# Two-layer encoder with pooling, dilated attention and gated convolutional MLP

A Trainium2 kernel in Tile, and a series of changes to it. Each change is traced through the code, then its result is given.

Each of the `DEPTH` layers projects 256 tokens on TensorE, with every fp32 operand split into a high and a low `F32R` part, then runs pooling, windowed attention, a residual projection and an MLP gated by a three-tap convolution. The `Weights` class loads raw fp32 weights by DMA and splits them on ScalarE and VectorE a few pieces ahead of the matmuls. In the MLP, `to_z` turns each token-major product through a DRAM tile into `zga`, `zg` or `zb`, and for each pair of 128-channel chunks `fetch_up`, `neighbours`, `activate`, `gate` and `keep_up` make two entries of `acts`, which `down` consumes. `PAIR_PLACES` fixes the place of each step in the hand-ordered stretch: `at_place` runs the `between` steps of a place by the end of its matmul step, and the `behind` steps after that, sorted by rank. Semaphore waits are generated from the tile accesses in the order in which the code makes them, so that order decides which value each reader gets.

## The inputs

The reference program's inputs, by name, type and shape:

~~~text
x: float32 [1, 256, 1024]
w_in: float32 [2, 1024, 7680]
w_pool: float32 [2, 4, 256, 256]
pool_scale: float32 [2, 1024]
w_a: float32 [2, 1024, 1024]
w_b: float32 [2, 512, 1024]
w_o: float32 [2, 1024, 1024]
norm1: float32 [2, 1024]
norm2: float32 [2, 1024]
w_up: float32 [2, 1024, 5632]
conv_w: float32 [2, 3, 2816]
conv_b: float32 [2, 2816]
w_down: float32 [2, 2816, 1024]
rel_bias: float32 [32, 12]
norm_f: float32 [1024]
~~~

## The kernel

This version passes the check below. Parts that the changes do not touch are left out, as marked.

~~~python
from contextlib import ExitStack
import numpy as np
import concourse.bass as bass
import concourse.tile as tile
from concourse import mybir
from concourse._compat import with_exitstack
from concourse.masks import make_identity
F32 = mybir.dt.float32
F32R = mybir.dt.float32r
AF = mybir.ActivationFunctionType
ALU = mybir.AluOpType
AX = mybir.AxisListType
P = 128
D = 1024
S = 256
DEPTH = 2
KD = D // P
HD = 128
HPG = 4
NG = 3
NH = HPG * NG
AW = NH * HD
DFF = 2816
NF = DFF // P
EPS = 1e-6
NEG = -(2.0**100)
WINDOWS = (2, 4, 8, 16)
PAD = 8
C_Q, C_K, C_V, C_GP, C_GA = 1024, 1024 + AW, 1024 + 2 * AW, 1024 + 3 * AW, 2048 + 3 * AW
NT = 5
WARM = ((P,) * 6, (P,))
POOLS = {("q", 1): (2, 2), ("k", 1): (0, 2)}
GROUPS = (("u", 1), ("u", 0), ("q", 0), ("k", 0), ("q", 2), ("k", 2), ("q", 1), ("k", 1))
NQ = NF // 4
MLP_GROUPS = (
    ("g", 0), ("a", 1), ("g", 1), ("a", 2), ("d", 0), ("g", 2), ("a", 3), ("g", 3), ("b", 20),
    ("a", 4), ("g", 4), ("d", 4), ("d", 8), ("d", 12), ("d", 16), ("d", 20),
)
PAIR_PLACES = (
    (11, 15), (14, 18), (19, 23), (23, 27), (31, 35), (35, 39), (40, 44), (44, 48), (51, 55), (56, 60),
    (53, 57),
)
HALVES = (slice(0, 512), slice(512, D))
SEGMENTS = (HALVES, (slice(0, 512), slice(512, 768), slice(768, D)))
def _buckets(rel):
    n = -rel
    ret = (n < 0).astype(np.int32) * 16
    n = np.abs(n)
    large = 8 + (np.log(np.maximum(n, 1) / 8) / np.log(1024 / 8) * 8).astype(np.int32)
    large = np.minimum(large, 15)
    return (ret + np.where(n < 8, n, large)).astype(np.int32)
def _bias_table():
    t = np.zeros((33, NT, 256), np.float32)
    delta = 127 - np.arange(255)
    for n, (e, dil) in enumerate(
        ((2 * delta, 1), (2 * delta + 1, 1), (2 * delta - 1, 1), (2 * delta, 4), (2 * delta, 16))
    ):
        valid = (e % dil == 0) & (np.abs(e) <= 64 * dil)
        b = _buckets(e)
        j = np.nonzero(valid)[0]
        t[b[j], n, j] = 1.0
        t[32, n, np.nonzero(~valid)[0]] = NEG
        t[32, n, 255] = NEG
    return t.reshape(33, NT * 256)
def _runs(n):
    t = _bias_table()[:32].reshape(32, NT, 256)[:, n]
    runs = []
    for b in range(32):
        places = np.nonzero(t[b])[0]
        if len(places):
            step = int(places[1] - places[0]) if len(places) > 1 else 1
            assert (np.diff(places) == step).all()
            runs.append((b, int(places[0]), len(places), step))
    return runs
def _edge_table():
    rows = []
    for w in WINDOWS:
        h = w // 2
        left = [w / (i + h) for i in range(h)]
        right = [w / (S - i + h) for i in range(S - h + 1, S)]
        rows.append(left + right + [1.0] * (16 - w + 1))
    return np.asarray(rows, np.float32).reshape(1, 64)
class Weights:
    RAW, BUFS, LOOK = 3, 5, 3
    def __init__(self, tc, pool, idle, small):
        self.tc, self.nc, self.pool, self.idle, self.small = tc, tc.nc, pool, idle, small
        self.loads, self.pieces = [], []
        self.n_loaded, self.n_split, self.n_got = 0, 0, 0
        self.raw, self.split = {}, {}
        self.live = set()
        self.behind, self.later = (), []
        self.last, self.rests = [None, None], {}
        self.between = []
        self.loads_behind = {}
        self.n_scaled, self.gains = 0, None
        self.by_hand, self.held_back = 0, []
    def add(self, src, shape, cuts, tag=None):
        n = len(self.loads)
        self.loads.append((src, shape, tag))
        return [(n, cut, c_shape) for cut, c_shape in cuts]
    def use(self, pieces, slots=()):
        slots = list(slots) + [None] * len(pieces)
        self.pieces += [p + (slot,) for p, slot in zip(pieces, slots)]
    def ahead(self, i):
        upto = min(n for n, *_ in self.pieces[i : i + 3])
        n = self.RAW
        while n and upto < len(self.loads):
            n -= self.loads[upto][2] is None
            upto += 1
        return upto
    def load(self, upto):
        while self.n_loaded < min(upto, len(self.loads)):
            src, shape, tag = self.loads[self.n_loaded]
            name = f"raw{self.n_loaded}"
            if tag is None:
                t = self.pool.tile([P, *shape], F32, tag="raw", bufs=self.RAW, name=name)
            elif tag == "gain":
                t = self.small.tile([P, *shape], F32, tag=tag, bufs=1, name=name)
            else:
                t = self.idle.tile([P, *shape], F32, tag=tag, name=name)
            held = self.loads_behind.get(self.n_loaded)
            with self.tc.issue_after(held.ins) if held and not self.by_hand else ExitStack():
                if isinstance(src, list):
                    for g, part in enumerate(src):
                        self.nc.sync.dma_start(out=t[:, :, 256 * g : 256 * g + 256], in_=part)
                else:
                    self.nc.sync.dma_start(out=t, in_=src)
            self.raw[self.n_loaded] = t
            self.n_loaded += 1
            if self.by_hand == 1:
                self.bring_back()
    def bring_back(self):
        while self.held_back:
            self.held_back.pop()()
    def load_by(self, n, first=None):
        src, shape, tag = self.loads[self.n_loaded]
        t = self.pool.tile([P, *shape], F32, tag="raw", bufs=self.RAW, name=f"raw{self.n_loaded}")
        self.raw[self.n_loaded] = t
        self.n_loaded += 1
        step = shape[0] // n
        for c in range(0, shape[0], step):
            queue = first if first and c == 0 else self.nc.sync
            queue.dma_start(out=t[:, c : c + step], in_=src[:, c : c + step])
            yield
    def queue_behind(self, insts, n, first=0):
        first = max(first, self.n_split)
        self.later = self.later[-3:] + [(insts, range(first, first + n))]
        self.behind = insts
    def _split(self, upto):
        nc = self.nc
        first = self.n_split
        while self.n_split < len(self.pieces):
            i = self.n_split
            n, cut, shape, slot = self.pieces[i]
            if i >= upto and (slot is None or i >= max(upto, first + 2) or i >= upto + 4 or i < 4):
                break
            if slot is None and len(self.live) == self.BUFS:
# ... lines 158 to 169 left out
    def run_between(self):
        while self.between:
            self.between.pop(0)()
    def open_next(self):
        nc, i = self.nc, self.n_split
        n, cut, shape, slot = self.pieces[i]
        if slot is None:
            self.live.add(i)
            h, l = (
                self.pool.tile([P, *shape], F32R, tag=tag, bufs=self.BUFS, name=f"{tag}{i}")
                for tag in ("wh", "wl")
            )
        else:
            tag, part, of = (*slot, 0, 1)[:3]
            if part == 0:
                self.shared = self.idle.tile([P, of, 2, *shape], F32R, tag=tag, name=f"{tag}{i}")
# ... lines 186 to 190 left out
            def make(n):
                if n == 0:
                    inst = nc.scalar.copy(out=h, in_=src)
                else:
                    inst = self.rests[i] = nc.vector.tensor_sub(out=l, in0=src, in1=h.bitcast(F32))
                self.last[n] = inst
                return inst
            return [(lambda: make(0), lambda: make(1))]
        def scaled(j):
            k = (i * shape[0] + j) % KD
            g = self.gains[:, k : k + 1]
            return (
                lambda: nc.scalar.activation(h[:, j], src[:, j], AF.Copy, scale=g),
                lambda: nc.vector.scalar_tensor_tensor(
                    out=l[:, j], in0=src[:, j], scalar=g, in1=h[:, j].bitcast(F32),
                    op0=ALU.mult, op1=ALU.subtract,
                ),
                lambda: nc.vector.tensor_scalar_mul(h[:, j], src[:, j], g),
            )
        return [scaled(j) for j in range(shape[0])]
    def get(self):
        i = self.n_got
        self.n_got += 1
        self._split(i + 1 + self.LOOK + (self.by_hand > 0))
        return i, self.split[i]
    def behind_rest(self, i):
        return self.tc.issue_after(self.rests[i].ins) if i in self.rests else ExitStack()
    def free(self, i):
        self.live.discard(i)
@with_exitstack
def encoder(ctx, tc, x, w_in, w_pool, pool_scale, w_a, w_b, w_o, norm1, norm2, w_up, conv_w,
            conv_b, w_down, rel_bias, norm_f, onehot, edges, out):
    nc = tc.nc
    const = ctx.enter_context(tc.tile_pool(name="const", bufs=1))
    wpool = ctx.enter_context(tc.tile_pool(name="weights", bufs=1))
    big = ctx.enter_context(tc.tile_pool(name="big", bufs=1))
    sm = ctx.enter_context(tc.tile_pool(name="small", bufs=2))
    acc = ctx.enter_context(tc.tile_pool(name="acc", bufs=4, space=bass.MemoryType.PSUM))
    mmp = ctx.enter_context(tc.tile_pool(name="mmp", bufs=4, space=bass.MemoryType.PSUM))
    dram = ctx.enter_context(tc.tile_pool(name="dram", bufs=1, space=bass.MemoryType.DRAM))
    W = Weights(tc, wpool, big, sm)
    def rows(w, r0, n=2, c0=0, width=1024, tag=None, pieces=2):
        src = w[r0 : r0 + n * P, c0 : c0 + width].rearrange("(k p) c -> p k c", p=P)
        h = n // pieces
        return W.add(
            src, (n, width), [((lambda t, j=j: t[:, j * h : (j + 1) * h, :]), (h, width)) for j in range(pieces)],
            tag,
        )
    def of_both(w, r0, c0):
        src = w[r0 : r0 + 512].rearrange("(k p) (g f) -> p k g f", p=P, g=2)[:, :, :, c0 : c0 + 256]
        return W.add(
            [src[:, :, g] for g in range(2)], (4, 512), [((lambda t, j=j: t[:, 2 * j : 2 * j + 2, :]), (2, 512)) for j in range(2)]
        )
    first_up = []
    for l in range(DEPTH):
# ... lines 246 to 253 left out
        for kind, n in GROUPS:
            c0 = {"u": 0, "q": C_Q, "k": C_K}[kind] + n * 512
            pieces = rows(w_in[l], 0, 4, c0, 512)
            if (kind, n) in POOLS:
                g, at = POOLS[kind, n]
                pieces[at:at] = W.add(
                    w_pool[l, g : g + 2].rearrange("g (k p) c -> p (g k) c", p=P), (4, 256),
                    [((lambda t: t), (4, 256))], "gain",
# ... lines 262 to 284 left out
    h = const.tile([P, 2, D], F32, name="h")
    xv = x[0].rearrange("(m t) d -> m t d", t=2)
    def gain(src):
        g = sm.tile([P, D], F32, tag="gain", bufs=1, name="gain")
        nc.sync.dma_start(out=g, in_=src.partition_broadcast(P))
        return g
    ident = const.tile([P, P], F32, name="ident")
    mhalf = const.tile([P, 1], F32, name="mhalf")
    gcol = const.tile([P, KD], F32, name="gcol")
    def begin():
        rows8 = sm.tile([KD, P], F32, tag="gain", bufs=1, name="grows")
        parts = [W.load_by(4, nc.scalar), W.load_by(4)]
        def part_of_x(queue, t, cc):
            queue.dma_start(out=h[:, t, cc], in_=xv[:, t, cc])
# ... lines 299 to 310 left out
        ps = mmp.tile([P, P], F32, tag="mm", name="warm_ps")
        warm(ps, ones, WARM[0])
        def gains():
            gp = mmp.tile([P, P], F32, tag="mm", name="gain_ps")
            nc.tensor.transpose(gp[:, 0:KD], rows8, ident[:KD, :KD])
            nc.vector.tensor_copy(gcol, gp[:, 0:KD])
        return gains, lambda widths: warm(ps, ones, widths)
    def warm(ps, a, widths):
        for n in widths:
            nc.tensor.matmul(ps[:, 0:n], a, a[:, 0:n], start=True, stop=True)
    prm = const.tile([P, DEPTH, 96], F32, name="prm")
    hps = const.tile([P, DEPTH, 8], F32, name="hps")
    edge = const.tile([P, 4, 16], F32, name="edge")
    def load_params():
        nc.sync.dma_start(out=edge.rearrange("p a b -> p (a b)"), in_=edges[0].partition_broadcast(P))
        rows = []
        for l in range(DEPTH):
            rowst = sm.tile([96, P], F32, tag="s", name="prow")
# ... lines 329 to 332 left out
        def turn(l):
            pt = mmp.tile([P, 512], F32, tag="mm", name="prm_ps")
            nc.tensor.transpose(pt[:, :96], rows[l], ident[:96, :96])
            nc.vector.tensor_copy(prm[:, l, :], pt[:, :96])
            nc.vector.tensor_scalar_mul(hps[:, l, :], prm[:, l, 88:96], 0.5)
        return turn
    bt = const.tile([P, HPG, NT * P], F32, name="bt")
    def build_bias():
        rbt = sm.tile([HPG, NG, 32], F32, tag="rb", bufs=1, name="rbt")
        fsb = big.tile([HPG, NT, 256], F32, tag="m2", name="fsb")
# ... lines 343 to 350 left out
        for n, g in ((0, 0), (1, 0), (3, 1), (4, 2)):
            for b, j, count, step in _runs(n):
                nc.gpsimd.tensor_copy(
                    fsb[:, n, j : j + (count - 1) * step + 1 : step],
                    rbt[:, g, b : b + 1].to_broadcast([HPG, count]),
                )
        nc.gpsimd.tensor_copy(fsb[:, 2, 64:192], fsb[:, 1, 65:193])
        fsb = fsb.rearrange("p a b -> p (a b)")
        yield
        fd = dram.tile([1, HPG * NT * 256], F32, name="fd")
# ... lines 361 to 366 left out
    def bias_of(t, hh):
        b = bt[:, hh]
        (pstep, pn), _ = b.ap
        blocks, first = (-2 * P, 4 * P - 1) if t == 0 else (-3 * P, 5 * P - 1)
        return bass.AP(b.tensor, b.offset + first, [[pstep, pn], [blocks, 2], [-1, 256]])
    class Norm:
        def __init__(self, fin, ahead=None):
            self.fin, self.ahead = fin, ahead
            self.xn = big.tile([P, 2, D], F32, tag="xn", name="xn")
            self.ss = [sm.tile([P, 4], F32, tag="ss", name="ss") for _ in range(2)]
        def add(self, t, n, cc, ps=None):
# ... lines 378 to 381 left out
            junk = sm.tile([P, 512], F32, tag="s", name="junk")
# ... lines 383 to 388 left out
            if n == 0:
                nc.gpsimd.tensor_scalar_add(ss[:, 3:4], ss[:, 0:1], EPS)
            else:
                nc.gpsimd.tensor_add(out=ss[:, 3:4], in0=ss[:, 3:4], in1=ss[:, n : n + 1])
            if cc.stop == D:
                r = sm.tile([P, 1], F32, tag="rstd", name="rstd")
                nc.gpsimd.tensor_tensor(out=r, in0=ss[:, 3:4], in1=mhalf, op=ALU.pow)
                return lambda: self.fin(t, r, self.xn[:, t, :])
            return None
    normed = {}
    def add_to_h(t, cc, ps):
        before = normed.get(0) if t else None
        with tc.issue_after(before.ins) if before else ExitStack():
            nc.vector.tensor_add(out=h[:, t, cc], in0=ps, in1=h[:, t, cc])
    def to_channels(x2, psum, g):
        tag = "acc" if psum is acc else "mm"
        def fin(t, r, xn):
# ... lines 406 to 411 left out
            for n in range(2):
                pt = psum.tile([P, 4, P], F32, tag=tag, name="xt_ps")
# ... lines 414 to 427 left out
    def store(t, r, xn):
        nc.vector.tensor_scalar_mul(xn[:, 0:512], xn[:, 0:512], r[:, 0:1])
        nc.sync.dma_start(out=ov[:, t, 0:512], in_=xn[:, 0:512])
        nc.scalar.mul(out=xn[:, 512:], in_=xn[:, 512:], mul=r[:, 0:1])
        nc.sync.dma_start(out=ov[:, t, 512:], in_=xn[:, 512:])
        yield
    class LastNorm(Norm):
        def add(self, t, n, cc, ps):
            if not (t and cc.stop == D):
                return super().add(t, n, cc, ps)
            ss = self.ss[t]
            junk = sm.tile([P, 512], F32, tag="s", name="junk")
# ... lines 440 to 442 left out
            r, r0, w, a = (
                sm.tile([P, 1], F32, tag=tag, name="rstd") for tag in ("rstd", "rz", "nm", "z")
            )
            nc.scalar.activation(r0, ss[:, n : n + 1], AF.Abs_reciprocal_sqrt, bias=ss[:, 3:4])
            nc.vector.tensor_scalar(a, ss[:, n : n + 1], ss[:, 3:4], -0.5, op0=ALU.add, op1=ALU.mult)
            nc.vector.scalar_tensor_tensor(
                out=w, in0=a, scalar=r0[:, 0:1], in1=r0, op0=ALU.mult, op1=ALU.mult
            )
            nc.vector.scalar_tensor_tensor(
                out=r, in0=w, scalar=1.5, in1=r0, op0=ALU.add, op1=ALU.mult
            )
            return lambda: self.finish(t, r, self.xn[:, t, :], ps)
# ... lines 455 to 467 left out
    def two_sums(x2, nk, *chunks):
        wide, rests = ([(c, k, kind) for c in chunks for k in range(nk)] for kind in (True, False))
        first = rests if turns["rest"] else wide
        last = wide if turns["rest"] else rests
        for steps in (first, last):
            for (ps, wh, wl), k, kind in steps:
                out, w, x = (ps, wh, x2[:, k]) if kind else (ps[:, 1], wl, x2[:, k, 0])
                nc.tensor.matmul(
                    out, w(k), x, start=(steps is first and k == 0),
                    stop=(steps is last and k == nk - 1), skip_group_check=turns["rest"],
                )
        turns["rest"] = not turns["rest"]
    def halves(a):
        return a.rearrange("p (t m) -> p t m", t=2)
    def row_mm(ps, ah, al, wh, wl, first, last, on):
        nc.tensor.matmul(ps, ah, wh, start=first, stop=False, skip_group_check=on)
        nc.tensor.matmul(ps, ah, wl, start=False, stop=False, skip_group_check=on)
        nc.tensor.matmul(ps, al, wh, start=False, stop=last, skip_group_check=on)
    def residual_mm(parts, n, done, hold=4, fill=None, whole=False):
        ps = [[acc.tile([P, 512], F32, tag="acc", name="res_ps") for _ in range(2)] for _ in range(2)]
        def one(part, ps_, t, cc, start, stop, on=False):
            ah, al, wh, wl = part
            row_mm(ps_, ah[:, t], al[:, t], wh[:, 0, cc], wl[:, 0, cc], start, stop, on)
# ... lines 491 to 506 left out
        if whole:
            cc = SEGMENTS[1][-1]
            rest = mmp.tile([P, D - cc.start], F32, tag="mm", name="res2_ps")
# ... lines 510 to 512 left out
        for t in range(2):
            for m, cc in enumerate(SEGMENTS[t]):
                c, c0 = divmod(cc.start, 512)
                res = ps[t][c][:, c0 : c0 + cc.stop - cc.start]
                if c0:
                    if whole:
                        res = rest
                    else:
                        add_to_h(t, cc, res)
                        res = mmp.tile([P, cc.stop - cc.start], F32, tag="mm", name="res2_ps")
# ... lines 523 to 542 left out
    def run(gen):
        for _ in gen:
            pass
    def v_tile():
        return acc.tile([P, 512], F32, tag="acc", name="v_ps")
    def v_sum(ps, x2, t, n, piece, last=3):
        _, (wh, wl) = piece
        passes = [(0, wh, 0), (0, wl, 0), (1, wh, 0), (0, wh, 1), (0, wl, 1), (1, wh, 1)]
        for m, (part, w, j) in enumerate(passes):
            nc.tensor.matmul(
                ps, x2[:, 2 * n + j, part, t, :], w[:, j, :], start=(n + m == 0),
                stop=(n == last and m == 5),
            )
    def by_tokens(x2, n, at_once=1, then=None, ps=None, begin=0, end=None):
        if ps is None:
            ps = [mmp.tile([P, 512], F32, tag="mm", name="t_ps") for _ in range(2)]
# ... lines 559 to 568 left out
    def to_chunks(rows, y, z, parts):
        nc.vector.transpose(out=y.rearrange("p q c j -> p c q j"), in_=rows)
        d = dram.tile([P, 4, P], F32, tag="turned", bufs=4, name="turned")
        nc.sync.dma_start(out=d, in_=y.rearrange("p q c j -> p q (c j)"))
        def reads():
            for q in range(4):
                nc.sync.dma_start(
                    out=z[32 * q : 32 * q + 32].rearrange("p a c j -> p a (c j)"),
                    in_=d[:, q].rearrange("(a i) x -> i a x", a=4),
                )
        def make():
            hi, lo = (p.rearrange("p c (a j) -> p a c j", a=4) for p in parts)
            nc.scalar.copy(out=hi, in_=z)
            return nc.vector.tensor_sub(out=lo, in0=z, in1=hi.bitcast(F32))
        return reads, make
    def cross(rows, y, z, name, but=1, after=None):
# ... lines 585 to 587 left out
        d = dram.tile([2 * P, 4, P], F32, tag=name, bufs=2, name=name)
# ... lines 589 to 592 left out
        def reads():
            for q in range(4):
                there = nc.sync.dma_start(
                    out=z[32 * q : 32 * q + 32].rearrange("p a c j -> p a (c j)"),
                    in_=d[:, q].rearrange("(a i) x -> i a x", i=32),
                )
            return there
# ... lines 600 to 604 left out
    def two_parts(tag, name):
        return big.tile([P, KD, 2, 2, P], F32R, tag=tag, name=name)
    def begin_values_of_x():
        gains, more = begin()
        W.gains = gcol
        raw_x = [
            big.tile([P, KD, 2, P], F32R, tag=tag, name=name) for tag, name in (("xn", "xuh"), ("q1", "xul"))
        ]
        xuh, xul = raw_x
        ss = [sm.tile([P, 4], F32, tag="ss", name="ss") for _ in range(2)]
        rs = [sm.tile([P, 1], F32, tag="rstd", name="rstd") for _ in range(2)]
        def turn_x(ts, c0, n):
            ks = slice(c0, c0 + n)
            pt = mmp.tile([P, n, len(ts), P], F32, tag="mm", name="xt_ps")
# ... lines 619 to 624 left out
            def keep():
                nc.scalar.copy(out=xuh[:, ks, tt, :], in_=pt)
                nc.vector.tensor_sub(
                    out=xul[:, ks, tt, :], in0=pt, in1=xuh[:, ks, tt, :].bitcast(F32)
                )
            return keep
        def square(t, n):
            cc = HALVES[n]
            junk = sm.tile([P, 512], F32, tag="p", bufs=3, name="junk")
            nc.scalar.activation(
                junk, h[:, t, cc], AF.Square, scale=D**-0.5, accum_out=ss[t][:, n : n + 1]
            )
            if n == 0:
                nc.gpsimd.tensor_scalar_add(ss[t][:, 3:4], ss[t][:, 0:1], EPS)
            else:
                nc.gpsimd.tensor_add(out=ss[t][:, 3:4], in0=ss[t][:, 3:4], in1=ss[t][:, 1:2])
                return nc.gpsimd.tensor_tensor(out=rs[t], in0=ss[t][:, 3:4], in1=mhalf, op=ALU.pow)
        fs = [big.tile([P, 4, 2, P], F32, tag=tag, name="xu") for tag in ("q0", "k0")]
        def whole(k, n):
            ks = slice(k, k + n)
            nc.vector.tensor_add(
                out=fs[k // 4][:, k % 4 : k % 4 + n], in0=xuh[:, ks].bitcast(F32),
                in1=xul[:, ks].bitcast(F32),
            )
        ps = [v_tile() for _ in range(2)]
        chunks, pieces = {}, []
        def split(k):
            if k % 2 == 0:
                pieces.append(W.n_split)
                chunks[k], chunks[k + 1] = W.open_next()
            return chunks[k]
        def product(t, k, kind):
            wh, wl = W.split[pieces[k // 2]]
            a, w = {"hh": (xuh, wh), "lh": (xul, wh), "hl": (xuh, wl)}[kind]
            first = k == 0 and kind == "hh"
            last = k == KD - 1 and kind == ("lh" if t else "hl")
            return nc.tensor.matmul(ps[t], a[:, k, t, :], w[:, k % 2, :], start=first, stop=last)
        def both(k):
            hi, lo, _ = split(k)
            hi()
            return lo()
        def products(*steps):
            for t, k, kinds in steps:
                for kind in kinds:
                    last = product(t, k, kind)
            return last
        def one_by_one(*steps):
            products(*((t, k, (kind,)) for k, kind in steps for t in (1, 0)))
# ... lines 673 to 718 left out
    def first_values(rs, raw_x, fs, whole, turn_params, done, keep_values):
        xuh, xul = raw_x
        x2 = two_parts("x", "x2")
        rows = mmp.tile([P, 2, P], F32, tag="mm", name="r_ps")
# ... lines 723 to 770 left out
    for l in range(DEPTH):
        vh = big.tile([P, 2, 512], F32R, tag="v0", name="vh")
        vl = big.tile([P, 2, 512], F32R, tag="gates", name="vl")
        v = big.tile([P, 2, 2 * 512], F32, tag="v1", name="v")
# ... lines 775 to 806 left out
        if l == 0:
            with tc.issue_after(W.behind[1].ins):
                bias = build_bias()
                next(bias)
        def of_chunk(z, i):
            return z[:, :, i].rearrange("p (t a) j -> p t a j", t=2)
        def all_tokens(a):
            return a.rearrange("p c t (a j) -> p (t a) c j", j=32)
        way = big.tile([P, 2, 2, 4, 4, 32], F32, tag="at2", name="way")
        kz = big.tile([P, 2, 2 * 4, 4, 32], F32, tag="k1", name="kz")
        q = big.tile([P, NH - HPG, 2, P], F32, tag="q1", name="q")
        pl2 = {
            j: big.tile([P, KD // 2, 2, 2, P], F32R, tag=tag, name="pl2")
# ... lines 820 to 822 left out
        z_of = {
            ("k", 1): kz[:, 0], ("k", 2): kz[:, 1],
            **{
                (kind, 0): big.tile([P, 2 * 4, 4, 32], F32, tag=tag, name=tag)
# ... lines 827 to 831 left out
        def fetch(*some):
            for gi in some:
                u = sm.tile([P, 2, S + 2 * PAD], F32, tag="u", name="u")
                nc.vector.memset(u[:, :, 0:PAD], 0.0)
                nc.vector.memset(u[:, :, PAD + S :], 0.0)
                for j in range(2):
                    nc.scalar.copy(
                        out=u[:, j, PAD : PAD + S].rearrange("p (a j t) -> p t a j", t=2, j=32),
                        in_=of_chunk(z_of.get(("u", gi // 2), passing), gi % 2 * 2 + j),
                    )
                us[gi] = u
        def pool_up(gi):
# ... lines 844 to 846 left out
            while sh < w:
                nxt = sm.tile([P, 2, S + 2 * PAD], F32, tag="us", name="us")
# ... lines 849 to 863 left out
            pd = sm.tile([P, 2, S], F32, tag="us", name="pd")
# ... lines 865 to 875 left out
        def pool_out():
            for j in (1, 0):
# ... lines 878 to 880 left out
                for gg in range(2):
                    ps = [mmp.tile([P, 2, S], F32, tag="mm", name="pool_ps") for _ in range(2)]
# ... lines 883 to 890 left out
                    po = [sm.tile([P, 2, P], F32, tag="u", name="po") for _ in range(2)]
# ... lines 892 to 895 left out
                    for oc in range(2):
                        sc = hps[:, l, first + oc : first + oc + 1]
                        nc.vector.scalar_tensor_tensor(
                            out=po[oc], in0=halves(ps[oc][:, 0]), scalar=sc, in1=po[oc],
                            op0=ALU.mult, op1=ALU.add,
                        )
                    yield
# ... lines 903 to 909 left out
        def part(kind):
            both = big.tile(
                [P, 2, HPG, 2, P], F32R, tag={"q": "xn", "k": "ybig"}[kind], name=f"{kind}hl"
            )
            hi, lo = (all_tokens(both[:, n]) for n in range(2))
            z = z_of[kind, 0]
            nc.scalar.copy(out=hi, in_=z)
            nc.vector.tensor_sub(out=lo, in0=z, in1=hi.bitcast(F32))
            first_parts[kind] = both[:, 0], both[:, 1]
        def scale_q(g):
            z = z_of.get(("q", g), passing)
            out = all_tokens(q[:, (g - 1) * HPG : g * HPG]) if g else z
            nc.scalar.mul(out=out, in_=z, mul=HD**-0.5)
# ... lines 923 to 945 left out
        def visit(*at):
            for f, *a in visits.pop(at, ()):
                f(*a)
        probs, ptiles, turned_z = {}, {}, []
        def scores(hh):
            (qh, ql), (kh, kl) = (first_parts[kind] for kind in "qk")
            for t in range(2):
                ps = acc.tile([P, 512], F32, tag="acc", name="s_ps")
# ... lines 954 to 964 left out
                s = sm.tile([P, 512], F32, tag="s", name="s")
                nm = sm.tile([P, 1], F32, tag="nm", name="nm")
                nc.vector.tensor_tensor_reduce(
                    out=s.rearrange("p (a b) -> p a b", a=2), in0=ps.rearrange("p (a b) -> p a b", a=2),
                    in1=bias_of(t, hh), scale=-1.0, scalar=3.0e38, op0=ALU.add, op1=ALU.min, accum_out=nm,
                )
                probs[hh, t] = s, nm
            ps, zs = [], []
            for t in range(2):
                s, nm = probs[hh, t]
                z = sm.tile([P, 1], F32, tag="z", name="z")
                p = sm.tile([P, 512], F32, tag="p", bufs=3, name="p")
# ... lines 977 to 979 left out
            rzs = [sm.tile([P, 1], F32, tag="rz", name="rz") for _ in range(2)]
# ... lines 981 to 984 left out
            y = sm.tile([P, 2, 4, 4, 32], F32, tag="gain", bufs=1, name="turning")
            cross(ps, y, turned_z[hh % 2], "turning")
        def turn(hh):
            z = turned_z[hh % 2]
            pth = sm.tile([P, 2, 2, P], F32R, tag="pth", bufs=1, name="pth")
            ptl = sm.tile([P, 2, 2, P], F32R, tag="us", name="ptl")
            hi, lo = (all_tokens(p) for p in (pth, ptl))
            nc.scalar.copy(out=hi, in_=z[:, :, 0:2])
            nc.vector.tensor_sub(out=lo, in0=z[:, :, 0:2], in1=hi.bitcast(F32))
            ptiles[hh] = pth, ptl, z
        def weigh(hh):
            pth, ptl, pt = ptiles[hh]
            ps = acc.tile([P, 2, P], F32, tag="acc", name="o_ps")
# ... lines 998 to 1014 left out
        def keep_gated(n):
            th, ps = gated.pop(n)
            if n == 0:
                gated["pa"] = big.tile([P, 2, D], F32, tag="xn", name="pa")
            for t in range(2):
                nc.vector.scalar_tensor_tensor(
                    out=gated["pa"][:, t, HALVES[n]], in0=th[t], scalar=1.0, in1=ps[t],
                    op0=ALU.add, op1=ALU.mult,
                )
        steps = {
# ... lines 1025 to 1039 left out
        def step():
            place = next(places)
            for f, *n in steps.pop(place, ()):
                f(*n)
            if place == 1:
                turned_z.extend(
                    big.tile([P, 2 * 4, 4, 32], F32, tag=tag, name="turned_p") for tag in ("q0", "k0")
                )
        with tc.manual_schedule():
            W.by_hand = 1
            for kind, n in GROUPS:
                ps = None
                for i in range(4):
                    ps = by_tokens(x2, 4, ps=ps, begin=i, end=i + 1)
                    if i == 3:
                        cross(ps, way[:, 0], z_of.get((kind, n), passing), "crossing")
                    visit(kind, n, i)
            W.bring_back()
            W.by_hand = 2
            assert not visits
            po2 = got["po2"]
            for n in range(2):
                ps = by_tokens(x2, 4, then=step)
                th = [sm.tile([P, 512], F32, tag="u", name="th") for _ in range(2)]
                for t in range(2):
                    nc.scalar.activation(th[t], ps[t], AF.Tanh, scale=0.5)
                if n == 0:
                    at2 = big.tile([P, HPG, 2, 2, P], F32R, tag="at2", name="at2")
                gated[n] = th, by_tokens(po2, 4, then=step)
            keep_gated(1)
            pa = gated["pa"]
            assert not steps
            g2 = gain(norm2[l])
            m2 = big.tile([P, 2, KD, 2, P], F32R, tag="m2", name="m2")
            mh, ml = m2[:, 0], m2[:, 1]
            first = None
            for n, cc in enumerate(HALVES):
                ps = None
                for i in range(4):
                    ps = by_tokens(x2, 4, ps=ps, begin=i, end=i + 1)
                    if n and i in (0, 3):
                        for part in first:
                            part[i // 3]()
                th = big.tile([P, 2, 512], F32, tag="gates", name="gates")
                for t in range(2):
                    nc.scalar.activation(th[:, t], ps[t], AF.Tanh, scale=0.5)
                ps = by_tokens(at2, 2, 2)
                ks = slice(4 * n, 4 * n + 4)
                y = big.tile([P, 2, 4, 4, 32], F32, tag=("q0", "k0")[n], name="turned")
                z = big.tile([P, 2, 4, 4, 32], F32, tag=("q1", "v0")[n], name="merged")
                first = []
                for t in range(2):
                    nc.vector.scalar_tensor_tensor(
                        out=th[:, t], in0=th[:, t], scalar=1.0, in1=ps[t], op0=ALU.add, op1=ALU.mult
                    )
                    nc.vector.tensor_add(out=th[:, t], in0=th[:, t], in1=pa[:, t, cc])
                    first.append(
                        to_chunks(th[:, t], y[:, t], z[:, t], (mh[:, ks, t], ml[:, ks, t]))
                    )
            attended = residual_mm(
                lambda k: (mh[:, k], ml[:, k]), KD, lambda *a: late["norm"].add(*a),
                fill=lambda: late["fill"](),
            )
            late = {}
            for reads, _ in first:
                reads()
            for i in range(4):
                next(attended)
                if i >= 2:
                    made = first[i - 2][1]()
        W.by_hand = 0
        x2 = two_parts("x", "x2")
        norm = Norm(to_channels(x2, acc, g2))
        entry = []
        def begin_mlp():
            ps, held = v_tile(), [W.get() for _ in range(4)]
            for n in range(3):
                v_sum(ps, x2, 0, n, held[n])
            entry.extend((held, ps))
            return lambda: v_sum(ps, x2, 0, 3, held[3])
        late.update(norm=norm, fill=begin_mlp)
        run(attended)
        g1 = gain(norm1[l + 1] if l + 1 < DEPTH else norm_f)
        acth, actl = (
            [
                big.tile([P, n, 2, P], F32R, tag=f"{tag}{j}", name=f"act{tag}{j}")
                for j, n in enumerate((HPG, NH - HPG))
            ]
            for tag in "qk"
        )
        acts = {}
        zg = big.tile([P, 2, 8, 4, 32], F32, tag="v1", name="zg")
        zga = big.tile([P, 2, 8, 4, 32], F32, tag="xn", name="zga")
        z_of = {(kind, n): z[:, n % 2] for kind, z in (("g", zg), ("a", zga)) for n in range(NQ)}
        z_of["b", 4 * NQ] = big.tile([P, 8, 4, 32], F32, tag="gates", name="zb")
        def branch(kind, f, count=1):
            n, c = divmod(f, 4)
            z, c = (z_of[kind, n], c) if n < NQ else (z_of["b", 4 * NQ], c + 2 * (kind == "g"))
            return z[:, :, c : c + count].rearrange("p (t a) c j -> p c t a j", t=2)
        def to_z(ps, z, *when):
            y = big.tile([P, 2, 4, 4, 32], F32, tag="v0", name="crossing")
            cross(ps, y, z, "crossing", *when)
        held, ps0 = entry
        ps1 = v_tile()
        for n in range(4):
            v_sum(ps1, x2, 1, n, held[n])
        for i, _ in held:
            W.free(i)
        to_z((ps0, ps1), z_of["a", 0], 2, W.behind[1])
        def steps_up(f):
            t = {}
            def row(j, c):
                k = j * NF + f + c
                return prm[:, l, k : k + 1]
            def fetch_up():
                for name, tag in (("a0", "u"), ("y", "s"), ("a2", "us")):
                    t[name] = sm.tile([P, 2, S], F32, tag=tag, name=name)
                for c in range(2):
                    a = branch("a", f + c)[:, 0]
                    for j, name in enumerate(("a0", "y", "a2")):
                        out = t[name][:, c].rearrange("p (a j t) -> p t a j", t=2, j=32)
                        if j == 1:
                            nc.scalar.activation(out, a, AF.Identity, bias=row(3, c), scale=row(1, c))
                        else:
                            nc.scalar.mul(out=out, in_=a, mul=row(j, c))
            def neighbours():
                y = t["y"]
                for out, a in ((y[:, :, 1:], t["a0"][:, :, : S - 1]), (y[:, :, : S - 1], t["a2"][:, :, 1:])):
                    nc.gpsimd.dma_start(out=out, in_=a, accum_op=ALU.add)
            def activate():
                nc.scalar.activation(t["y"], t["y"], AF.Gelu_apprx_tanh)
            def gate():
                g = t["g"] = sm.tile([P, 2, 2, P], F32, tag="p", bufs=3, name="g")
                nc.vector.tensor_mul(
                    out=g.rearrange("p c t (a j) -> p c t a j", j=32),
                    in0=t["y"].rearrange("p c (a j t) -> p c t a j", t=2, j=32), in1=branch("g", f, 2),
                )
            def keep_up():
                n = f % NH
                ah, al = (x[n >= HPG][:, n - HPG * (n >= HPG) :][:, 0:2] for x in (acth, actl))
                nc.scalar.copy(out=ah, in_=t["g"])
                nc.vector.tensor_sub(out=al, in0=t["g"], in1=ah.bitcast(F32))
                for c in range(2):
                    acts[f + c] = (ah[:, c], al[:, c])
            return fetch_up, neighbours, activate, gate, keep_up
        between, behind = {}, {}
        for f, (p1, p3) in zip(range(0, NF, 2), PAIR_PLACES):
            fetch_up, neighbours, activate, gate, keep_up = steps_up(f)
            for at, p, rank, step in (
                (behind, p1, 2, fetch_up), (behind, p1, 3, neighbours), (behind, p1 + 3, 1, activate),
                (between, p3, 0, gate), (behind, p3, 0, keep_up),
            ):
                at.setdefault(p, []).append((rank, f, step))
        def at_place(p, make, *first):
            W.between = [*first, *(step for _, _, step in sorted(between.pop(p, ()), key=lambda x: x[:2]))]
            r = make()
            W.run_between()
            for _, _, step in sorted(behind.pop(p, ()), key=lambda x: x[:2]):
                step()
            return r
        late = {}
        begun = []
        def begin_values():
            ps, held = v_tile(), [W.get() for _ in range(4)]
            for n in range(3):
                v_sum(ps, x2, 0, n, held[n])
            begun.extend((held, ps))
            return lambda: v_sum(ps, x2, 0, 3, held[3])
        down = residual_mm(
            lambda k: acts[k], NF, lambda *a: late["norm"].add(*a),
            fill=begin_values if l + 1 < DEPTH else None, whole=(l + 1 == DEPTH),
        )
        ps = by_tokens(x2, 4)
        to_z(ps, z_of["g", 0], 0, W.last[1])
        with tc.manual_schedule():
            W.by_hand = 1
            place, turn = 8, ()
            for kind, n in MLP_GROUPS[1:]:
                ps = None
                for i in range(4):
                    if not between and not behind:
                        break
                    if kind == "d":
                        at_place(place, lambda: next(down), *turn)
                    else:
                        ps = at_place(place, lambda: by_tokens(x2, 4, ps=ps, begin=i, end=i + 1), *turn)
                    turn = ()
                    place += 1
                if kind != "d":
                    turn = (lambda ps=ps, z=z_of[kind, n]: to_z(ps, z),)
            if l + 1 == DEPTH:
                r0 = sm.tile([P, 1], F32, tag="z", name="z")
                nc.scalar.activation(r0, nc.const_aps.tensor(1.0, (P, 1), F32), AF.Abs_reciprocal_sqrt)
        W.by_hand = 0
        if l + 1 < DEPTH:
            x2 = two_parts("x", "x2")
            late["norm"] = Norm(to_channels(x2, mmp, g1))
        else:
            late["norm"] = LastNorm(store, g1)
        run(down)
_INS = ['x', 'w_in', 'w_pool', 'pool_scale', 'w_a', 'w_b', 'w_o', 'norm1', 'norm2', 'w_up', 'conv_w',
        'conv_b', 'w_down', 'rel_bias', 'norm_f']
_OUTS = [((1, S, D), 'float32')]
def kernel(**inputs):
    import concourse.bacc as _bacc
    from concourse.bass_utils import run_bass_kernel_spmd as _run
    nc = _bacc.Bacc("TRN2", target_bir_lowering=False, num_devices=1)
    given = {name: np.ascontiguousarray(inputs[name]) for name in _INS}
    given["onehot"] = _bias_table()
    given["edges"] = _edge_table()
    arrays, args = {}, []
    for name, a in given.items():
        arrays[f"in_{name}_dram"] = a
        args.append(
            nc.dram_tensor(f"in_{name}_dram", a.shape, mybir.dt.from_np(a.dtype), kind="ExternalInput").ap()
        )
    for i, (shape, dtype) in enumerate(_OUTS):
        dt = mybir.dt.from_np(np.dtype(dtype))
        args.append(nc.dram_tensor(f"out_{i}_dram", shape, dt, kind="ExternalOutput").ap())
    with tile.TileContext(nc) as tc:
        encoder(tc, *args)
    r = _run(nc, [arrays], core_ids=[0])
    got = tuple(r.results[0][f"out_{i}_dram"] for i in range(len(_OUTS)))
    return got[0]
~~~

## The check

Each version is built for the chip and then run in the instruction-level simulator with its race detector on. The run must end, and the outputs must be finite and agree with the reference within bounds. A version can fail by a data race (a PSUM bank conflict among them), a semaphore race, a deadlock, NaN or inf, wrong values, a read of memory that it has not written, or a refusal by the build. The simulator fills memory that was never written with NaN and refuses most reads of bytes that still belong to an earlier tile. Tile gives a tile its slot at its first write; tiles of one tag take their slots in the order in which the code first writes them, while other ready work may be reordered; a deadlock over slots is found when the kernel is built.

## Change 1, to the kernel above

This one passes the check and is taken as given; some later changes start from it.

~~~diff
--- before.py
+++ after.py
@@ -33,12 +33,11 @@
 GROUPS = (("u", 1), ("u", 0), ("q", 0), ("k", 0), ("q", 2), ("k", 2), ("q", 1), ("k", 1))
 NQ = NF // 4
 MLP_GROUPS = (
-    ("g", 0), ("a", 1), ("g", 1), ("a", 2), ("d", 0), ("g", 2), ("a", 3), ("g", 3), ("b", 20),
+    ("g", 0), ("a", 1), ("g", 1), ("d", 0), ("a", 2), ("g", 2), ("a", 3), ("g", 3), ("b", 20),
     ("a", 4), ("g", 4), ("d", 4), ("d", 8), ("d", 12), ("d", 16), ("d", 20),
 )
 PAIR_PLACES = (
-    (11, 15), (14, 18), (19, 23), (23, 27), (31, 35), (35, 39), (40, 44), (44, 48), (51, 55), (56, 60),
-    (53, 57),
+    (11, 14), (14, 16), (19, 22), (23, 26), (31, 34), (35, 38), (40, 42), (44, 46), (51, 54), (56, 58), (53, 56),
 )
 HALVES = (slice(0, 512), slice(512, D))
 SEGMENTS = (HALVES, (slice(0, 512), slice(512, 768), slice(768, D)))
@@ -1164,8 +1163,8 @@
                             nc.scalar.mul(out=out, in_=a, mul=row(j, c))
             def neighbours():
                 y = t["y"]
-                for out, a in ((y[:, :, 1:], t["a0"][:, :, : S - 1]), (y[:, :, : S - 1], t["a2"][:, :, 1:])):
-                    nc.gpsimd.dma_start(out=out, in_=a, accum_op=ALU.add)
+                nc.vector.tensor_add(out=y[:, :, 1:], in0=y[:, :, 1:], in1=t["a0"][:, :, : S - 1])
+                nc.vector.tensor_add(out=y[:, :, : S - 1], in0=y[:, :, : S - 1], in1=t["a2"][:, :, 1:])
             def activate():
                 nc.scalar.activation(t["y"], t["y"], AF.Gelu_apprx_tanh)
             def gate():
@@ -1186,7 +1185,7 @@
         for f, (p1, p3) in zip(range(0, NF, 2), PAIR_PLACES):
             fetch_up, neighbours, activate, gate, keep_up = steps_up(f)
             for at, p, rank, step in (
-                (behind, p1, 2, fetch_up), (behind, p1, 3, neighbours), (behind, p1 + 3, 1, activate),
+                (behind, p1, 2, fetch_up), (between, p1 + 1, 1, neighbours), (behind, p1 + 1, 1, activate),
                 (between, p3, 0, gate), (behind, p3, 0, keep_up),
             ):
                 at.setdefault(p, []).append((rank, f, step))
~~~

## Change 2, on top of change 1

~~~diff
--- before.py
+++ after.py
@@ -33,7 +33,7 @@
 GROUPS = (("u", 1), ("u", 0), ("q", 0), ("k", 0), ("q", 2), ("k", 2), ("q", 1), ("k", 1))
 NQ = NF // 4
 MLP_GROUPS = (
-    ("g", 0), ("a", 1), ("g", 1), ("d", 0), ("a", 2), ("g", 2), ("a", 3), ("g", 3), ("b", 20),
+    ("g", 0), ("a", 1), ("g", 1), ("a", 2), ("d", 0), ("g", 2), ("a", 3), ("g", 3), ("b", 20),
     ("a", 4), ("g", 4), ("d", 4), ("d", 8), ("d", 12), ("d", 16), ("d", 20),
 )
 PAIR_PLACES = (
~~~

The change puts `("d", 0)` back after `("a", 2)` in `MLP_GROUPS` and keeps the retimed `PAIR_PLACES`. Two things are to be checked: whether each `fetch_up` and `gate` reads its half of `zga` or `zg` after the matching `to_z` and before the next one overwrites it, and whether every `acts` entry is written before `down` reads it and reused only afterwards.

With `("d", 0)` after `("a", 2)`, the groups start at 8, 12, 16, 20, 24 and so on, and each `to_z` is the first step of the next group's first place. The `a` halves are sent at 12, 20, 32 and 44 and their first `fetch_up` comes at 19, 31, 40 and 51. The `g` halves 1 to 4 are sent at 16, 28, 36 and 48 and their first `gate` comes at 22, 34, 42 and 54. `("b", 20)` is sent at 40 and read at 53 and 56. Overwriting comes later than the last reader: `zga[:, 0]` is read at 14 and 35 and resent at 20 and 44, `zga[:, 1]` is read at 23 and resent at 32. `zg[:, 0]` is read at 16 and 38 and resent at 28 and 48, `zg[:, 1]` is read at 26 and resent at 36.

`("d", 0)` reads entries 0 to 3 at 20 to 23, and `keep_up` wrote them at 14 and 16. Storage goes by `f % NH`, with `NH` 12, so entries 12 to 15 rewrite it at 42 and 46. Entries 16 to 21 rewrite 4 to 9 at 54, 58 and 56, after the reads at 48 to 53.

Verdict: it passes the check.

Result: the version passed the check.

## Change 3, to the kernel above

~~~diff
--- before.py
+++ after.py
@@ -1164,8 +1164,8 @@
                             nc.scalar.mul(out=out, in_=a, mul=row(j, c))
             def neighbours():
                 y = t["y"]
-                for out, a in ((y[:, :, 1:], t["a0"][:, :, : S - 1]), (y[:, :, : S - 1], t["a2"][:, :, 1:])):
-                    nc.gpsimd.dma_start(out=out, in_=a, accum_op=ALU.add)
+                nc.vector.tensor_add(out=y[:, :, 1:], in0=y[:, :, 1:], in1=t["a0"][:, :, : S - 1])
+                nc.vector.tensor_add(out=y[:, :, : S - 1], in0=y[:, :, : S - 1], in1=t["a2"][:, :, 1:])
             def activate():
                 nc.scalar.activation(t["y"], t["y"], AF.Gelu_apprx_tanh)
             def gate():
~~~

The change replaces the two accumulating DMAs in `neighbours` with two in-place `nc.vector.tensor_add` instructions at the same place in the schedule. Two things are to be checked: whether each shifted add reads and writes the same elements of `t["y"]`, with the second adding to the first's result, and whether both adds come after the writes of `fetch_up` and before `activate`.

In the first add, `out` and `in0` are both `y[:, :, 1:]`, two runs of 255 elements at the same addresses, and `in1` is the separate tile `t["a0"]`. An element is therefore read and rewritten at its own address. The second add does the same on `y[:, :, : S - 1]`. The two overlap in columns 1 to 254, where the second reads what the first wrote. The Trainium skill's page "VectorE: DVE Perf Modes" says that such a read on one engine needs a semaphore, and both adds name the same tile in traced order, so that wait is generated. Column 0 gets only `a2` and column 255 only `a0`, which are the edges of a three-tap sum.

At place `p1`, `behind` is sorted by rank, so `fetch_up` at 2 runs before `neighbours` at 3, and the ScalarE writes of `a0`, `y` and `a2` precede the adds. `activate` is in `behind` at `p1 + 3`, and `gate` in `between` at `p3`, which is `p1 + 4` in all eleven pairs. The order is writes, adds, Gelu, product.

Verdict: it passes the check.

Result: the version passed the check.

## Change 4, on top of change 1

~~~diff
--- before.py
+++ after.py
@@ -1163,8 +1163,8 @@
                             nc.scalar.mul(out=out, in_=a, mul=row(j, c))
             def neighbours():
                 y = t["y"]
-                nc.vector.tensor_add(out=y[:, :, 1:], in0=y[:, :, 1:], in1=t["a0"][:, :, : S - 1])
-                nc.vector.tensor_add(out=y[:, :, : S - 1], in0=y[:, :, : S - 1], in1=t["a2"][:, :, 1:])
+                for out, a in ((y[:, :, 1:], t["a0"][:, :, : S - 1]), (y[:, :, : S - 1], t["a2"][:, :, 1:])):
+                    nc.gpsimd.dma_start(out=out, in_=a, accum_op=ALU.add)
             def activate():
                 nc.scalar.activation(t["y"], t["y"], AF.Gelu_apprx_tanh)
             def gate():
~~~

The change turns the two vector adds in `neighbours` back into accumulating DMAs from the GpSimd queue, leaving `neighbours` and `activate` at place `p1 + 1`. Two things are to be checked: whether both DMAs have landed in `t["y"]` before `activate` reads it at that same place, and whether the second DMA starts its accumulate on the overlapping bytes only after the first has finished.

At place `p1 + 1`, `neighbours` is in `between` and `activate` in `behind`. `at_place` finishes `W.run_between()` before it walks `behind`, so both `nc.gpsimd.dma_start` calls are traced before the Gelu. `activate` takes `t["y"]` as input and output, and that tile is the `out` of both DMAs. The tracked dependency makes ScalarE wait for each DMA's completion. The Trainium skill's page "DMA: Bandwidth & Descriptors" states that the full increment of 16 means all data landed, so sharing a place costs only waiting. `gate` stands at `p3`, `p1 + 2` or `p1 + 3`, after `activate`.

The first DMA writes columns 1 to 255 of `t["y"]` and the second columns 0 to 254, so 254 columns overlap. The same page says that two DMAs of one queue are not ordered by the queue and that an accumulate needs a wait on the earlier one. The two writes to one tile overlap, so that wait is generated in front of the second issue. `fetch_up`, behind `p1`, has written `a0`, `y` and `a2` earlier in the trace, so each accumulate reads values that are already written.

Verdict: it passes the check.

Result: the version passed the check.

## Change 5, on top of change 1

~~~diff
--- before.py
+++ after.py
@@ -1185,7 +1185,7 @@
         for f, (p1, p3) in zip(range(0, NF, 2), PAIR_PLACES):
             fetch_up, neighbours, activate, gate, keep_up = steps_up(f)
             for at, p, rank, step in (
-                (behind, p1, 2, fetch_up), (between, p1 + 1, 1, neighbours), (behind, p1 + 1, 1, activate),
+                (behind, p1, 2, fetch_up), (behind, p1, 3, neighbours), (behind, p1 + 3, 1, activate),
                 (between, p3, 0, gate), (behind, p3, 0, keep_up),
             ):
                 at.setdefault(p, []).append((rank, f, step))
~~~

The change moves `neighbours` to `behind` at `p1`, after `fetch_up`, and `activate` to `behind` at `p1 + 3`, with the shortened `PAIR_PLACES` kept. Two things are to be checked: whether the vector adds follow all the writes of `fetch_up` to `t["a0"]`, `t["y"]` and `t["a2"]`, and whether `activate` rewrites `t["y"]` before `gate` reads it at `p3` for every pair.

At place `p1`, `behind` now holds `fetch_up` with rank 2 and `neighbours` with rank 3, and `at_place` sorts by `x[:2]`. The ScalarE writes of `t["a0"]`, `t["y"]` and `t["a2"]` are traced first, and the two adds read those tiles afterwards. The convolution sum in `t["y"]` is complete.

`activate` is in `behind` at `p1 + 3`, while `gate` is in `between` at `p3`. For the first pair, `(11, 14)`, both fall on place 14, where `W.run_between()` runs `gate` before any `behind` step; `keep_up`, rank 0, also precedes `activate`, rank 1. For the second pair, `(14, 16)`, `gate` runs at 16 and `activate` at 17. `p3 - p1` is 3 in seven pairs and 2 in four, so in none of the eleven does the Gelu come first.

The generated waits follow this order and make `activate` wait for `gate` to finish reading. `gate` multiplies the raw sum, `keep_up` stores it in `acth` and `actl`, and the Gelu rewrites a tile that nothing reads again. Both layers add an MLP without its activation to `h`, so the output is wrong.

Verdict: it gives wrong values.

Result: the version gave wrong values.

~~~text
output 0 (1, 256, 1024): relative error 6.124e-01 (under 2e-2 is asked for); farthest at (0, 196, 766): 3.9934771060943604 for -4.533162593841553
~~~
